# A change to a kernel

A Trainium2 kernel in raw Bass. Each change is traced through the code before it is run; then its result is given, and at the end why.

## The inputs

From the reference program:

~~~python
D_MODEL = 1024
BATCH = 1
SEQ = 256
DEPTH = 2
N_MEM = 256
A_HEADS = 4
A_QK_DIM = 64
A_V_DIM = 2 * A_QK_DIM
A_QK_COLS = A_HEADS * 2 * A_QK_DIM
A_WIDTH = A_HEADS * A_V_DIM
POOL_WINDOWS = (2, 4, 8, 16)
POOL_GROUPS = len(POOL_WINDOWS)
POOL_GROUP_DIM = (D_MODEL // 2) // POOL_GROUPS
POOL_WIDTH = POOL_GROUPS * POOL_GROUP_DIM
EVEN_IN = 2 * A_QK_COLS + A_WIDTH + POOL_WIDTH
EVEN_MIX = A_WIDTH + POOL_WIDTH
CONV_WIDTH = 3
CONV_DIM = D_MODEL
X_HEADS = 4
X_HEAD_DIM = D_MODEL // X_HEADS
D_FF = 4 * D_MODEL
REL_BUCKETS = 32
REL_MAX_EXACT = REL_BUCKETS // 2
REL_MAX_DIST = 128
Q_BLOCK = 128
N_EVEN = (DEPTH + 1) // 2
N_ODD = DEPTH // 2
EPS = 1e-6
DEPTH_2 = 1
FOX_HEADS = 8
FOX_HEAD_DIM = 64
FOX_WIDTH = FOX_HEADS * FOX_HEAD_DIM
RET_HEADS = 4
RET_HEAD_DIM = 128
RET_WIDTH = RET_HEADS * RET_HEAD_DIM
MIX_WIDTH = FOX_WIDTH + RET_WIDTH
D_FF_2 = 4 * D_MODEL
RET_CHUNK = 128
ROPE_BASE = 10000.0
N_MOD = 6
IN_COLS = 4 * FOX_WIDTH + FOX_HEADS + 4 * RET_WIDTH
def setup_inputs(seed=0):
    out = dict(first_inputs(seed))
    for name, value in second_inputs(seed + 1).items():
        if name != "x":
            out[name + "_2"] = value
    return out
def setup_inputs(seed=0):
    import zlib
    import numpy as np
    out = dict(_drawn_inputs(seed))
    spreads = {}
    factors = {'mem_norm_g': 8.0,
     'norm_xattn_g': 8.0,
     'final_norm_g': 2.728,
     'lambda_q1': 8.0,
     'subln_g': 4.621,
     'q_norm_gain_2': 8.0,
     'k_norm_gain_2': 8.0,
     'fox_out_gain_2': 30.102,
     'ret_out_gain_2': 27.244}
    for name, (base, spread) in spreads.items():
        noise = np.random.default_rng([zlib.crc32(name.encode()), seed]).standard_normal(out[name].shape)
        drawn = base * np.exp(spread * noise) if base else spread * noise
        out[name] = __import__('jax').numpy.asarray(drawn.astype(out[name].dtype))
    for name, factor in factors.items():
        out[name] = (out[name] * factor).astype(out[name].dtype)
    return out
~~~

## The kernel

This version passes the check below. Parts that the changes do not touch are left out, as marked.

~~~python
from contextlib import ExitStack
import math
import numpy as np
import concourse.bass as bass
from concourse import mybir
F32 = mybir.dt.float32
F32R = mybir.dt.float32r
BF16 = mybir.dt.bfloat16
ALU = mybir.AluOpType
ACT = mybir.ActivationFunctionType
AX_X = mybir.AxisListType.X
P = 128
D = 1024
S = 256
T = S // P
KC = D // P
NB = 512
HC = KC // 2
HALF = HC * NB
# ... lines 20 to 35 left out
SECTIONS = [
# ... lines 37 to 55 left out
    ("fq", _blocks("in2", [0])),
# ... lines 57 to 65 left out
UNIT = {}
# ... lines 67 to 69 left out
    UNIT[_name] = len(UNITS)
# ... lines 71 to 86 left out
def split_count(p):
    return HC * (p + 1) if p < 2 else 2 * HC + p - 1
# ... lines 89 to 103 left out
def constants():
# ... lines 105 to 124 left out
    c["second"] = np.concatenate([tri] + tables, axis=1).astype(f)
# ... lines 126 to 142 left out
def program(nc, ctx, d, out):
# ... lines 144 to 149 left out
    raw = sb("raw", [P, RING, HC, NB])
    hi = sb("hi", [P, RING, HC, NB], F32R)
    lo = sb("lo", [P, RING, HC, NB], F32R)
# ... lines 153 to 156 left out
    with nc.sbuf_tensor("mt", [P, KC, 2, S], F32R) as mt:
# ... lines 158 to 162 left out
    work = sb("work", [P, 11264])
# ... lines 164 to 205 left out
    bucket_m, rel, bias_row = w(10368, 384), w(10752, 4), w(10756, 384)
# ... lines 207 to 222 left out
    def squares_of(x, t):
        return head_sq[:, t, :] if x in ("fk", "fq") else out_sq
# ... lines 225 to 240 left out
    row_dram = nc.dram_tensor("bias_row_store", (4, 384), F32, kind="Internal").ap()
    rows_dram = nc.dram_tensor("bias_rows", (4, P, 384), F32, kind="Internal").ap()
    landed = [sem(f"half_landed{n}") for n in range(RING)]
    chunk_landed = [sem(f"first_chunks_landed{n}") for n in range(HC)]
# ... lines 245 to 253 left out
    bias_stored, out_stored = sem("bias_stored"), sem("out_stored")
# ... lines 255 to 267 left out
    x_hi = signal("first_rows_hi", range(HC))
# ... lines 269 to 307 left out
    HEAD_TILES = [(x, t) for x in ("fk", "fq", "fo", "ro") for t in range(T)]
# ... lines 309 to 335 left out
    def fill(label):
        return fills[label][1]
    def read(label):
        n, _, k = fills[label]
        return freed[n], k
    def free(label):
        return freed[fills[label][0]], 1
    def bank(label):
        return ps[:, fills[label][0], :]
# ... lines 345 to 359 left out
    def _(pe):
        XT, YT_, MT = (xt_hi, xt_lo, xt), (yt_hi, yt_lo), (mt_hi, mt_lo, mt)
# ... lines 362 to 372 left out
        def used(mm, u, b, label=None):
            p = POS[(u, b)]
            mm.then_inc(half_used, 1)
            if label is not None:
                n, _, k = fills[label]
                fills[label] = (n, (half_used, p + 1), k)
        def need(u, b):
            pe.wait_ge(lo_ready, split_count(POS[(u, b)]))
        def wait_all(waits):
            for wait in waits:
                pe.wait_ge(*wait)
        def unit_w(u, x, banks, waits=((), ()), hooks={}):
            for b in range(2):
                slot = POS[(u, b)] % RING
                for j in range(4):
                    if (b, j) in hooks:
                        hooks[b, j]()
                    if j == 0:
                        need(u, b)
                        wait_all(waits[b])
                    if b == 0 and j % 2 == 0:
                        claim(banks[j // 2], ("u", u, j // 2))
                    o = ps[:, banks[j // 2], (j % 2) * S:(j % 2 + 1) * S]
                    for k in range(HC):
                        c = b * HC + k
                        for n, (xs, ws) in enumerate(((x[0], hi), (x[0], lo), (x[1], hi))):
                            mm = pe.matmul(o, ws[:, slot, k, j * P:(j + 1) * P], xs[:, c, :],
                                           start=(c == 0 and n == 0 and j % 2 == 0),
                                           stop=(c == KC - 1 and n == 2), skip_group_check=True)
                    if b == 1 and j == 1:
                        filled_by(mm, ("u", u, 0))
                used(mm, u, b, ("u", u, 1) if b else None)
        def unit_m(u, x, banks, waits=((), ()), hooks={}):
            def upper(b, j):
                if b == 0:
                    claim(banks[j], ("u", u, j))
                for k in range(HC):
                    mm = pe.matmul(ps[:, banks[j], :], hi[:, POS[(u, b)] % RING, k, j * P:(j + 1) * P],
                                   flat(x[2][:, b * HC + k]), start=(b == 0 and k == 0),
                                   stop=(b == 1 and k == HC - 1), skip_group_check=True)
                return mm
            def lower(b, j):
                for k in range(HC):
                    mm = pe.matmul(ps[:, banks[j], 0:S], lo[:, POS[(u, b)] % RING, k, j * P:(j + 1) * P],
                                   x[0][:, b * HC + k, :], start=False, stop=False, skip_group_check=True)
                return mm
            for b, parts in ((0, (upper, lower)), (1, (lower, upper))):
                for part in parts:
                    for j in range(4):
                        if part is parts[0]:
# ... lines 423 to 429 stand in the diff
                            filled_by(mm, ("u", u, j))
                used(mm, u, b, ("u", u, 3) if b else None)
        def tile_half(u, b, x, t, n, first, last, hooks={}, key=None, lower=None):
            slot = POS[(u, b)] % RING
            for k in range(HC):
                if key + (k,) in hooks:
                    hooks[key + (k,)]()
                c = b * HC + k
                for i, (xs, ws) in enumerate(((x[0], hi), (x[0], lo), (x[1], hi))):
                    if lower is not None and k == 0 and i == 2:
                        pe.wait_ge(*lower)
                    mm = pe.matmul(ps[:, n, :], xs[:, c, t * P:(t + 1) * P], ws[:, slot, k, :],
                                   start=(first and k == 0 and i == 0), stop=(last and k == HC - 1 and i == 2),
                                   skip_group_check=True)
            return mm
        def unit_x(u, x, banks, norm=None, hooks={}):
            for t in range(T):
                for b in range(2):
                    if (t, b) in hooks:
                        hooks[t, b]()
                    if u > 0 or t > 0 or b > 0:
                        need(u, b)
                    if norm is not None:
                        pe.wait_ge(*turned_hi.at((norm, t, b)))
                    if b == 0:
                        claim(banks[t], ("u", u, t))
                    mm = tile_half(u, b, x, t, banks[t], b == 0, b == 1, hooks, (t, b),
                                   None if norm is None else read((norm, t, b)))
                    if t == 0 and b == 1:
                        filled_by(mm, ("u", u, 0))
                    if t == 1:
                        used(mm, u, b, ("u", u, 1) if b else None)
        def pair(u, waits=((), ()), hooks={}, first=True, last=True):
            for n in range(2):
                need(u + n, 0)
                wait_all(waits[0])
                for t in range(T):
                    if (0, n, t) in hooks:
                        hooks[0, n, t]()
                    if first:
                        claim(2 * t + n, ("pair", u, n, t))
                    mm = tile_half(u + n, 0, YT_, t, 2 * t + n, first, False, hooks, (0, n, t))
                used(mm, u + n, 0)
            for t in range(T):
                for n in range(2):
# ... lines 475 to 477 left out
                    if (1, n, t) in hooks:
                        hooks[1, n, t]()
                    mm = tile_half(u + n, 1, YT_, t, 2 * t + n, False, last, hooks, (1, n, t))
# ... lines 481 to 486 left out
        def transposes(n, t):
            pe.wait_ge(*normed.at((n, t)))
            for j in range(2):
                o = claim(turn_bank(t, j), (n, t, j))
                for k in range(HC):
                    c = j * HC + k
                    mm = pe.transpose(o[:, k * P:(k + 1) * P], hn[:, t, c * P:(c + 1) * P], ident[:, :])
                filled_by(mm, (n, t, j))
        def transposes_by_half(n, t):
            for j in range(2):
                pe.wait_ge(*rows_ready.at((n, t, j)))
                o = claim(turn_bank(t, j), (n, t, j))
                for k in range(HC):
                    c = j * HC + k
# ... lines 501 to 510 left out
        def turn_probs(grp, e, heads, tiles, part=0, n=6):
            o = claim(n, ("t", grp, part))
            for i, (a, b) in enumerate([(a, b) for a in heads for b in tiles]):
                mm = pe.transpose(o[:, i * P:(i + 1) * P], e[:, a, b * P:(b + 1) * P], ident[:, :])
            filled_by(mm, ("t", grp, part))
# ... lines 516 to 521 left out
        def bias_rows():
            pe.wait_ge(loaded["rel"], 32)
            o = claim(6, "bias_row")
            filled_by(pe.matmul(o[0:4, 0:384], rel[0:BUCKETS, :], bucket_m[0:BUCKETS, :], start=True, stop=True),
                      "bias_row")
        def first_rows(t):
            pe.wait_ge(loaded[f"x{t}"], 16)
            for n in range(HC):
# ... lines 530 to 536 left out
        def first_unit(u):
            for c in range(KC):
                b, k = c // HC, c % HC
# ... lines 540 to 551 left out
                if k == HC - 1:
# ... lines 553 to 575 left out
        unit_w(UNIT["l0_q"], XT, (2, 3))
        unit_w(UNIT["l0_k"], XT, (0, 1), hooks={(0, 2): key_scales})
# ... lines 578 to 599 left out
        unit_x(UNIT["l0_v"], XT, (2, 3),
               hooks={(0, 1): turn("mem")[0], (1, 0): turn("mem")[1], (1, 1): pooled})
# ... lines 602 to 648 left out
        diff_scores(0)()
        unit_w(kv0, MT, (0, 1), split("mem"), {(0, 2): diff_scores(1), (1, 1): diff_turn(0)})
        unit_w(kv0 + 1, MT, (2, 3), hooks={(0, 0): diff_scores(2), (0, 1): diff_values(0), (0, 2): diff_turn(1),
                                           (1, 0): diff_scores(3), (1, 1): diff_values(1), (1, 3): diff_turn(2)})
        unit_x(kv0 + 2, MT, (0, 1), hooks={(0, 1): diff_turn(3), (0, 1, 2): diff_values(2), (1, 0): diff_values(3),
                                           (1, 1): diff_rows_turned(0)})
        unit_x(kv0 + 3, MT, (2, 3), hooks={(0, 1): diff_rows_turned(1)})
        pair(UNIT["l0_out"], ((yt_ready.at(("pool", 1)),), (read(("do", 0)), read(("do", 1)))))
        def cross(x):
            u, uo = UNIT["q" + x[1]], UNIT["o" + x[1]]
            def keys(c):
                return kx[:, c, :] if x == "x1" and c < 4 else kv_k[:, c, :]
            def scores(hd):
                for n in range(2):
                    pe.wait_ge(*read(("u", u + hd // 2, 2 * (hd % 2) + n)))
                o = claim(4 + hd % 2, ("s", (x, hd)))
                for t in range(T):
                    for dc in range(2):
                        c = 2 * hd + dc
                        mm = pe.matmul(o[:, t * S:(t + 1) * S], cq_t[:, c, t * P:(t + 1) * P], keys(c),
                                       start=(dc == 0), stop=(dc == 1), skip_group_check=True)
                filled_by(mm, ("s", (x, hd)))
            def turns(hd):
                pe.wait_ge(*probs_ready.at((x, hd)))
                e = cut(hn[:, hd // 2, (hd % 2) * NB:(hd % 2 + 1) * NB], 2)
                o = claim(6 + hd % 2, ("t", (x, hd)))
                for mt in range(2):
                    for t in range(T):
                        mm = pe.transpose(o[:, (2 * mt + t) * P:(2 * mt + t + 1) * P],
                                          e[:, t, mt * P:(mt + 1) * P], ident[:, :])
                filled_by(mm, ("t", (x, hd)))
            def values(hd):
                pe.wait_ge(*read(("t", (x, hd))))
                n = 6 + hd % 2 if hd < 2 else 4 + hd % 2
                o = claim(n, ("o", (x, hd)))
                for dc in range(2):
                    c = 2 * hd + dc
                    for mt in range(2):
                        mm = pe.matmul(o[:, dc * S:(dc + 1) * S], kv_v[:, mt, c * P:(c + 1) * P],
                                       flat(p_t[:, hd % 2, 2 * mt:2 * mt + 2, :]),
                                       start=(mt == 0), stop=(mt == 1), skip_group_check=True)
                filled_by(mm, ("o", (x, hd)))
            def both(f, a, b):
                def run():
                    f(a)
# ... lines 694 to 700 stand in the diff
            waits = ((read(("o", (x, 0))), read(("o", (x, 1)))), None)
            return uo, waits, hooks, x
        def cross_out(x, more={}):
            uo, waits, hooks, _ = cross(x)
            late = [("o", (x, 2)), ("o", (x, 3))]
            def late_heads():
                for label in late:
                    pe.wait_ge(*read(label))
            pair(uo, (waits[0], ()), {**hooks, (1, 0, 0): late_heads, **more})
        def mlp(m, n, by_tile=False, late={}):
            u0 = UNIT[f"mlp{m}"]
            def hidden_turned(t):
                pe.wait_ge(*hid_sq.at((m, 0, 0, t)))
                o = claim(4 + t, ("hid", m, t))
                for k in range(HC):
                    mm = pe.transpose(o[:, k * P:(k + 1) * P], hn[:, t, k * P:(k + 1) * P], ident[:, :])
                filled_by(mm, ("hid", m, t))
            for j in range(4):
                u = u0 + 4 * j
                w0, w1 = ((hid_ready.at((m, j, c)),) if (m, j, c) not in BY_TILE else None for c in range(2))
# ... lines 721 to 729 stand in the diff
                    unit_m(u + 1, XT, range(4, 8))
                else:
                    unit_m(u, XT, range(4, 8))
                    unit_m(u + 1, XT, range(4, 8))
                pair(u + 2, (w0, w1), late if j == 3 else {}, first=(j == 0), last=(j == 3))
        pair_late = (1, 1, 1, 2)
        def filler_w(name, n):
            unit_w(UNIT[name], MT, (0, 1), hooks={(0, 2): turn(n)[0], (1, 0): turn(n)[1]})
        def filler_x(name, n):
            unit_x(UNIT[name], MT, (0, 1), hooks={(0, 1): turn(n)[0], (1, 0): turn(n)[1]})
        filler_w("kv1a", "x0")
        cross_out("x0")
        filler_w("kv1b", "mlp0")
        mlp(0, "mlp0")
        filler_x("kv1c", "mix1")
        for n in range(6):
            if n % 3 == 0:
                unit_m(UNIT["conv"] + n, XT, (2, 3, 0, 1), split("mix1") if n == 0 else ((), ()),
                       {(1, 0): mod_turn(0, 7)} if n == 3 else {})
            else:
                unit_w(UNIT["conv"] + n, XT, (4, 5) if n % 3 == 1 else (6, 7))
        pair(UNIT["conv_out"], ((yt_ready.at(("conv", 0)),), (yt_ready.at(("conv", 1)),)))
        filler_x("kv1d", "x1")
        cross_out("x1", {pair_late: lambda: transposes("mlp1", 0)})
        mlp(1, "mlp1", by_tile=True, late={(1, 1, 1, 3): lambda: transposes_by_half("mix2", 0)})
        unit_x(UNIT["fk"], XT, (0, 1), "mix2", {(1, 0): lambda: transposes_by_half("mix2", 1)})
        pe.wait_ge(*ff_ready.at(0))
        pe.wait_ge(pad_set, 2)
        o = claim(4, "ff")
        for c in range(KC):
            for n, (xs, ws) in enumerate(((xt_hi, ff_hi), (xt_hi, ff_lo), (xt_lo, ff_hi))):
                mm = pe.matmul(o[:, 0:S], ws[:, 8 * c:8 * c + P], xs[:, c, :], start=(c == 0 and n == 0),
                               stop=(c == KC - 1 and n == 2), skip_group_check=True)
        filled_by(mm, "ff")
        def forget_turned():
            pe.wait_ge(*lf_step.at("l"))
            o = claim(5, "lf")
            for t in range(T):
                mm = pe.transpose(o[:, t * 8:(t + 1) * 8], lf_z[0:8, t * P:(t + 1) * P], ident[0:8, 0:8])
            filled_by(mm, "lf")
        def forget_sums():
            pe.wait_ge(loaded["const2"], 16)
            pe.wait_ge(*read("lf"))
            o = claim(6, "cum")
            lf0, lf1 = lf_nat[:, 0:8], lf_nat[:, 8:16]
# ... lines 775 to 781 stand in the diff
                if x == "fk":
                    pe.wait_ge(*read("cum"))
                else:
                    pe.wait_ge(*ones_set.at(0))
                for i in range(2):
                    o = claim(b + i, ("aug", x, t, i))
                    for k in range(4):
                        mm = pe.transpose(o[0:65, k * P:(k + 1) * P], src[:, t, 4 * i + k, :], ident[:, :])
                    filled_by(mm, ("aug", x, t, i))
            return run
        unit_x(UNIT["fv"], XT, (0, 1), hooks={(0, 1): aug_turned("fk", k_aug, 0, 4), (1, 0): aug_turned("fk", k_aug, 1, 6),
                                              (1, 1): aug_turned("fq", q_aug, 0, 4)})
        aug_turned("fq", q_aug, 1, 6)()
        def fox_scores(g, b):
            qt, heads = (0, range(4 * g, 4 * g + 4)) if g < 2 else (1, range(2 * (g - 2), 2 * (g - 2) + 2))
            nk = P * (qt + 1)
            def run():
                for i in range(2):
                    for t in range(qt + 1):
                        pe.wait_ge(*read(("aug", "fk", t, i)))
                    pe.wait_ge(*read(("aug", "fq", qt, i)))
                o = claim(b, ("fs", g))
                for i, hd in enumerate(heads):
                    pe.matmul(o[:, i * nk:(i + 1) * nk], fq_t[0:65, hd, qt * P:(qt + 1) * P], fk_t[0:65, hd, 0:nk],
                              start=(i == 0), stop=False, skip_group_check=True)
                for i, hd in enumerate(heads):
                    mm = pe.matmul(o[:, i * nk + qt * P:(i + 1) * nk], ident_bf[:, :], mask_bf[:, :],
                                   start=False, stop=True, skip_group_check=True)
                filled_by(mm, ("fs", g))
            return run
        def together(*runs):
            def run():
                for r in runs:
                    r()
            return run
        unit_x(UNIT["rq"], XT, (2, 3), hooks={(0, 0): together(fox_scores(0, 4), fox_scores(1, 5)),
                                              (0, 1): together(fox_scores(2, 6), fox_scores(3, 7)),
                                              (1, 1): together(fox_scores(4, 4), fox_scores(5, 5))})
        def fox_turned(n, b):
            def run():
                for g in ((0, 1) if n < 2 else (2 + n - 2,)):
                    pe.wait_ge(*read(("fs", g)))
                o = claim(b, ("et", n))
                for k in range(4):
                    if n < 2:
# ... lines 827 to 855 left out
        unit_x(UNIT["rk"], XT, (0, 1), hooks={(0, 0): together(fox_turned(0, 6), fox_turned(1, 7)),
# ... lines 857 to 860 left out
        unit_x(UNIT["rv"], XT, (2, 3), hooks={(0, 0): fox_turned(5, 6), (0, 1): fox_values(1, 7), (1, 0): mod_turn(1, 6),
# ... lines 862 to 872 left out
        unit_x(UNIT["fog"], XT, (0, 1), hooks={(0, 1): together(*rk_turned), (1, 0): together(ret_scores(0), ret_scores(1)),
# ... lines 874 to 889 left out
        unit_x(UNIT["rg"], XT, (2, 3), hooks={(0, 1): together(ret_values(0, 4), ret_values(1, 5)),
# ... lines 891 to 899 left out
    def _(sp):
        for t in range(T):
            sp.dma_start(h[:, t, :], d["x"][t * P:(t + 1) * P, :]).then_inc(loaded[f"x{t}"], 16)
        for p, (u, b) in enumerate(ORDER[0:2]):
            for n in range(2):
                ks = slice(2 * n, 2 * n + 2)
                sp.dma_start(raw[:, p, ks], d["weights"][2 * u + b][:, ks]).then_inc(chunk_landed[2 * p + n], 16)
# ... lines 907 to 923 left out
    def _(act):
# ... lines 925 to 932 left out
        def hi_chunk(p, k):
            halves[0] = p + 1
            act.wait_ge(chunk_landed[2 * p + k // 2], 16)
            act.activation(hi[:, p, k], raw[:, p, k], ACT.Copy).then_inc(hi_ready, 1)
        def first_hi(n):
            label = ("mix0", n)
            act.wait_ge(*fill(label))
            for k in range(2):
                c = 2 * n + k
                op = act.activation(xt_hi[:, c, :], cut(bank(label), 2)[:, k, :], ACT.Copy, scale=gain_col[:, c:c + 1])
            op.then_inc(*x_hi.up(n))
        def hi_half(p):
# ... lines 945 to 949 left out
            if ORDER[p][0] - UNIT["out2"] in (0, 1):
                gains = "retg" if ORDER[p][1] else "foxg"
                for k in range(HC):
                    ins = act.activation(hi[:, p % RING, k], raw[:, p % RING, k], ACT.Copy, scale=col(gains, k))
                ins.then_inc(hi_ready, 1)
            elif ORDER[p][0] - UNIT["l0_out"] in (0, 1) and ORDER[p][1] == 1:
                act.wait_ge(*subln_ready.at(0))
                act.activation(hi[:, p % RING], raw[:, p % RING], ACT.Copy, scale=col("subln")).then_inc(hi_ready, 1)
            elif ORDER[p][0] in QUERIES:
                act.activation(hi[:, p % RING], raw[:, p % RING], ACT.Copy, scale=1.0 / 16).then_inc(hi_ready, 1)
            else:
                act.activation(hi[:, p % RING], raw[:, p % RING], ACT.Copy).then_inc(hi_ready, 1)
        def hi_in_pieces(p, name):
# ... lines 963 to 966 left out
            act.activation(hi[:, p % RING, 0:2], raw[:, p % RING, 0:2], ACT.Copy).then_inc(*hi_piece.up(name))
            act.activation(hi[:, p % RING, 2:4], raw[:, p % RING, 2:4], ACT.Copy).then_inc(hi_ready, 1)
# ... lines 969 to 971 left out
        def copy0(u, dst, mid=None, scale=None):
            refill(u, 0)
            if mid is not None:
# ... lines 975 to 978 left out
            (act.activation(dst, src, ACT.Copy) if scale is None else act.activation(dst, src, ACT.Copy, scale=scale))\
                .then_inc(*free(("u", u, 0)))
            refill(u, 1)
        def low_parts(u, dst, parts=range(2)):
            for n in parts:
# ... lines 984 to 987 left out
                act.activation(dst[:, 2 * n:2 * n + 2, :], ps[:, b0:b0 + 2, S:NB], ACT.Copy)\
                    .then_inc(*low_kept.up((u, n)))
        def keep_low(u, dst):
            refill(u, 0)
            low_parts(u, dst)
            refill(u, 1)
        def stream(u):
            refill(u, 0)
            refill(u, 1)
        def sum_squares(n, t, b, src):
            c = 2 * stat_tiles.index((n, t)) + b
            junk = late[:, (2 * t + b) * NB:(2 * t + b + 1) * NB] if n == "mlp2" else hn[:, t, b * NB:(b + 1) * NB]
            act.activation(junk, src[:, b * NB:(b + 1) * NB], ACT.Square, scale=1.0 / 32,
                           accum_out=stat[:, c:c + 1]).then_inc(*squares.up((n, t, b)))
        def residual_squares(n, u, t):
            for b in range(2):
                act.wait_ge(*read(("u", u + b, t)))
                sum_squares(n, t, b, h[:, t, :])
        def turned_hi_part(n, t, j, dst):
            act.wait_ge(*fill((n, t, j)))
            act.activation(dst[:, j * HC:(j + 1) * HC, t * P:(t + 1) * P], cut(bank((n, t, j)), HC),
                           ACT.Copy).then_inc(*turned_hi.up((n, t, j)))
        def turned_hi_parts(n, t, dst):
            for j in range(2):
                turned_hi_part(n, t, j, dst)
        def keep_turned(grp, dst, part=0):
            label = ("t", grp, part)
            act.wait_ge(*fill(label))
            n = dst.shape[1]
            act.activation(dst, cut(bank(label), 4)[:, 0:n, :], ACT.Copy).then_inc(*free(label))
        def mod_kept(n):
            act.wait_ge(*fill(("mod", n)))
            act.activation(mod_t[n], bank(("mod", n))[0:24, 0:P], ACT.Copy).then_inc(*free(("mod", n)))
        def split_hi(label, dst, src, *wait):
            act.wait_ge(*wait)
            act.activation(dst, src, ACT.Copy).then_inc(*yt_hi_ready.up(label))
        act.dma_start(ident[:, :], d["ident"]).then_inc(loaded["ident"], 16)
        act.dma_start(gain_rows, d["gains"][0].rearrange("(c p) -> c p", c=KC)).then_inc(loaded["gain_mix0"], 16)
        act.dma_start(bucket_m[0:BUCKETS, :], d["bucket"]).then_inc(loaded["rel"], 16)
        act.dma_start(rel[0:BUCKETS, :], d["rel_bias"]).then_inc(loaded["rel"], 16)
        act.wait_ge(*fill("gain_col"))
        act.activation(gain_col[:, :], bank("gain_col")[:, 0:KC], ACT.Copy).then_inc(*free("gain_col"))
        act.wait_ge(*read("gain_col"))
        first_hi(0)
        for c in range(KC):
            hi_chunk(c // HC, c % HC)
            if c % 2 and c + 1 < KC:
# ... lines 1035 to 1042 stand in the diff
            for b in range(2):
                sum_squares("mix0", t, b, h[:, t, :])
# ... lines 1045 to 1050 stand in the diff
        first_rstd = stat_tiles.index(("mix0", 0))
        copy0(UNIT["l0_u"], u_nat[:, 0, :], lambda: act.wait_ge(*rstd_done.at(("mix0", 0))),
              rstd[:, first_rstd:first_rstd + 1])
        copy0(UNIT["l0_q"], q_t[:, 0:2, :])
        act.wait_ge(*fill("key_scale"))
        act.activation(key_scale, bank("key_scale")[:, 0:S], ACT.Copy).then_inc(*free("key_scale"))
        act.wait_ge(loaded["mem"], 32)
        for t in range(T):
            for b in range(2):
                sum_squares("mem", t, b, mem_rows[:, t, :])
        stream(UNIT["l0_k"])
        for b in range(2):
            act.wait_ge(*fill(("pool_t", b)))
            act.activation(pool_t[:, 2 * b:2 * b + 2, :], cut(bank(("pool_t", b)), 2), ACT.Copy)\
                .then_inc(*free(("pool_t", b)))
        for n in range(2):
            act.wait_ge(*read(("u", UNIT["l0_k"], n)))
        turned_hi_parts("mem", 0, mt_hi)
        turned_hi_parts("mem", 1, mt_hi)
        act.wait_ge(*fill(("u", UNIT["l0_v"], 0)))
        act.activation(v_nat[:, 0, :], bank(("u", UNIT["l0_v"], 0)), ACT.Copy,
                       scale=rstd[:, first_rstd:first_rstd + 1]).then_inc(*free(("u", UNIT["l0_v"], 0)))
        for b in range(2):
            label = ("pool_y", b)
            act.wait_ge(*fill(label))
            for a in range(2):
                g = 2 * b + a
                ins = act.activation(pool_y[:, g, :], cut(bank(label), 2)[:, a, :], ACT.Copy,
                                     scale=col("pool_scale", g))
            ins.then_inc(*free(label))
            split_hi(("pool", b), yt_hi[:, 2 * b:2 * b + 2, :], pool_y[:, 2 * b:2 * b + 2, :],
                     *read(label))
        def diff_exps(g):
            nk = P * (g % 2 + 1)
            e = hn[:, g % 2, :].rearrange("p (s a k) -> p s a k", s=2, a=2)
            act.wait_ge(*shift_ready.at(("d", g)))
            for s in range(2):
                for a in range(2):
                    n = 4 * g + 2 * s + a
                    ins = act.activation(e[:, s, a, 0:nk], e[:, s, a, 0:nk], ACT.Exp, bias=shift[:, n:n + 1],
                                         accum_out=total[:, n:n + 1])
            ins.then_inc(*diff_exp.up(g))
        def diff_keep(g):
            keep_turned(("d", g), a_t[:, g % 2, 0:2 * (g % 2 + 1), :])
        def diff_squares(hg):
            label = ("o", ("d", hg))
            act.wait_ge(*fill(label))
            act.activation(diff_sq[:, hg, :], bank(label), ACT.Square, scale=P ** -0.5).then_inc(*diff_squared.up(hg))
        def diff_hi(hg):
            split_hi(("diff", hg), yt_hi[:, 4 + 2 * hg:6 + 2 * hg, :], cut(bank(("do", hg)), 2), *fill(("do", hg)))
        kv0 = UNIT["kv0"]
        refill(UNIT["l0_v"], 0)
        diff_exps(0)
        refill(UNIT["l0_v"], 1)
        diff_exps(1)
        diff_keep(0)
        copy0(kv0, kv_k[:, 0:2, :])
        diff_exps(2)
        diff_keep(1)
# ... lines 1110 to 1114 left out
        act.activation(kv_k[:, 4:6, :], cut(bank(("u", kv0 + 1, 0)), 2), ACT.Copy).then_inc(*free(("u", kv0 + 1, 0)))
# ... lines 1116 to 1134 left out
        def boundary_by_tile(n, u, m):
# ... lines 1136 to 1148 left out
            for t in range(T):
# ... lines 1150 to 1156 left out
                act.activation(yt_hi[:, 0:4, t * P:(t + 1) * P], cut(bank(("hid", m, t)), 4), ACT.Copy)\
                    .then_inc(*hid_hi_tile.up((m, 0, 0, t)))
            refill(v, 1)
        def cross(x):
# ... lines 1161 to 1169 left out
            def keep(hd):
                act.wait_ge(*fill(("t", (x, hd))))
                act.activation(p_t[:, hd % 2], cut(bank(("t", (x, hd))), 4), ACT.Copy).then_inc(*free(("t", (x, hd))))
# ... lines 1173 to 1193 left out
        def mlp(m, done=0):
            for j in range(4):
                u = UNIT[f"mlp{m}"] + 4 * j
                for c in range(2):
# ... lines 1198 to 1201 left out
                    act.activation(yt_hi[:, 4 * c:4 * c + 4, :], cut(hn[:, c, :], 4), ACT.Copy)\
# ... lines 1203 to 1235 left out
        act.activation(ff_hi[:, 0:64], ff_raw, ACT.Copy).then_inc(*ff_hi_ready.up(0))
# ... lines 1237 to 1258 left out
        for t in range(T):
            act.wait_ge(*fin_r.at(("1", t)))
            act.activation(h[:, t, :], hgn[:, t, :], ACT.Copy, scale=rstd[:, 14 + t:15 + t]).then_inc(*h_scaled.up(t))
# ... lines 1262 to 1280 left out
        head_squares("fq", 0, ("u", UNIT["fq"], 0), 64)
        act.wait_ge(*fill("lf"))
        act.activation(lf_nat, bank("lf")[:, 0:16], ACT.Copy).then_inc(*free("lf"))
        head_squares("fq", 1, ("u", UNIT["fq"], 1), 64)
        refill(UNIT["fq"], 0)
        def aug_kept(t):
            act.wait_ge(*gk_ready.at(0))
            for i in range(2):
                label = ("aug", "fk", t, i)
                act.wait_ge(*fill(label))
                act.activation(fk_t[0:65, 4 * i:4 * i + 4, t * P:(t + 1) * P], cut(bank(label)[0:65], 4), ACT.Copy,
                               scale=gk[0:65, :]).then_inc(*free(label))
        aug_kept(0)
        refill(UNIT["fq"], 1)
        aug_kept(1)
        def tile_copy(u, t, dst):
            label = ("u", UNIT[u], t)
            act.wait_ge(*fill(label))
            act.activation(dst, bank(label), ACT.Copy).then_inc(*free(label))
# ... lines 1300 to 1310 left out
        def fox_kept(n):
# ... lines 1312 to 1314 left out
            act.activation(dst, cut(bank(label), 4), ACT.Copy).then_inc(*free(label))
# ... lines 1316 to 1336 left out
        def rope_kept(x, t, dst):
            label = ("rt", x, t)
            act.wait_ge(*fill(label))
            act.activation(dst[:, :, t * P:(t + 1) * P], cut(bank(label), 4), ACT.Copy).then_inc(*free(label))
# ... lines 1341 to 1373 left out
    def _(dve):
        steps = [0]
        halves = [0]
        def step(ins, wait=True):
# ... lines 1378 to 1381 left out
        def lo_chunk(p, k):
            halves[0] = p + 1
            dve.wait_ge(hi_ready, HC * p + k + 1)
# ... lines 1385 to 1393 left out
        def lo_half(p):
# ... lines 1395 to 1397 left out
            if ORDER[p][0] - UNIT["out2"] in (0, 1):
                gains = "retg" if ORDER[p][1] else "foxg"
                for k in range(HC):
# ... lines 1401 to 1417 left out
        def lo_piece(p, ks, name):
            assert p == halves[0]
            if ks[1] < HC:
# ... lines 1421 to 1427 left out
            if ks[1] < HC:
# ... lines 1429 to 1434 left out
        def copy1(u, dst, mid=None, scale=None):
            refill(u, 0)
            if mid is not None:
# ... lines 1438 to 1441 left out
            (dve.tensor_copy(dst, src) if scale is None else dve.tensor_scalar(dst, src, scale, None, ALU.mult))\
                .then_inc(*free(("u", u, 1)))
            refill(u, 1)
        def sums(u, dst, parts=range(4)):
            for n in parts:
# ... lines 1447 to 1474 left out
        def turned_lo_part(n, t, j, dst, upper):
            dve.wait_ge(*turned_hi.at((n, t, j)))
            part = (slice(None), slice(j * HC, (j + 1) * HC), slice(t * P, (t + 1) * P))
            dve.tensor_tensor(dst[part], cut(bank((n, t, j)), HC), upper[part].bitcast(F32),
                              ALU.subtract).then_inc(*free((n, t, j)))
        def turned_lo_parts(n, t, dst, upper):
            for j in range(2):
                turned_lo_part(n, t, j, dst, upper)
        def split_lo(label, part, src):
            dve.wait_ge(*yt_hi_ready.at(label))
            dve.tensor_tensor(yt_lo[part], src, yt_hi[part].bitcast(F32), ALU.subtract)\
# ... lines 1486 to 1491 left out
        for c in range(KC):
            lo_chunk(c // HC, c % HC)
# ... lines 1494 to 1533 left out
        for b in range(2):
            part = (slice(None), slice(2 * b, 2 * b + 2), slice(None))
            split_lo(("pool", b), part, pool_y[part])
# ... lines 1537 to 1585 left out
        def diff_lo(hg):
            part = (slice(None), slice(4 + 2 * hg, 6 + 2 * hg), slice(None))
            dve.wait_ge(*yt_hi_ready.at(("diff", hg)))
            dve.tensor_tensor(yt_lo[part], cut(bank(("do", hg)), 2), yt_hi[part].bitcast(F32), ALU.subtract)\
# ... lines 1590 to 1682 left out
        def boundary_by_tile(n, u, m):
# ... lines 1684 to 1701 left out
            for t in range(T):
# ... lines 1703 to 1710 left out
                part = (slice(None), slice(0, 4), slice(t * P, (t + 1) * P))
                dve.tensor_tensor(yt_lo[part], cut(bank(("hid", m, t)), 4), yt_hi[part].bitcast(F32), ALU.subtract)\
                    .then_inc(*free(("hid", m, t)))
            refill(v, 1)
        def cross(x):
# ... lines 1716 to 1730 left out
            def out_lo(hd):
                part = (slice(None), slice(2 * hd, 2 * hd + 2), slice(None))
                dve.wait_ge(*yt_hi_ready.at((x, hd)))
                dve.tensor_tensor(yt_lo[part], cut(bank(("o", (x, hd))), 2), yt_hi[part].bitcast(F32), ALU.subtract)\
# ... lines 1735 to 1761 left out
        def mlp(m):
            for j in range(4):
                u = UNIT[f"mlp{m}"] + 4 * j
                for c in range(2):
# ... lines 1766 to 1775 left out
                    part = yt_lo[:, 4 * c:4 * c + 4, :]
                    dve.tensor_tensor(part, cut(r, 4), yt_hi[:, 4 * c:4 * c + 4, :].bitcast(F32), ALU.subtract)\
# ... lines 1778 to 1923 left out
        head_means("fq", 0)
        by_head("fq", 0, ("u", UNIT["fq"], 0), q_aug[:, 0, :, 0:64])
        dve.wait_ge(*fill("cum"))
        dve.tensor_scalar(k_aug[:, :, :, 64], cut(bank("cum")[:, 0:16], 2), -1.0, None, ALU.mult).then_inc(*free("cum"))
        head_means("fq", 1)
        by_head("fq", 1, ("u", UNIT["fq"], 1), q_aug[:, 1, :, 0:64])
        stream_after("fq")
        def aug_kept(t):
            for i in range(2):
                label = ("aug", "fq", t, i)
# ... lines 1934 to 1998 left out
        def mixed_lo(x, t):
            c = 0 if x == "fo" else 4
            part = (slice(None), slice(c, c + 4), slice(t * P, (t + 1) * P))
            dve.wait_ge(*yt_hi_ready.at(("mixed", x, t)))
            dve.tensor_tensor(yt_lo[part], cut(bank(("mixed", x, t)), 4), yt_hi[part].bitcast(F32), ALU.subtract)\
# ... lines 2004 to 2006 left out
            decay(a)
        gate_mix("fo", 0, fo_nat, 0)
        gate_mix("fo", 1, fo_nat, 0)
        refill(UNIT["fog"], 0)
        head_means("ro", 0)
        by_head("ro", 0, ("no", "ro", 0), cut(ro_nat[:, 0, :], 4))
        head_means("ro", 1)
        by_head("ro", 1, ("no", "ro", 1), cut(ro_nat[:, 1, :], 4))
        mixed_lo("fo", 0)
        mixed_lo("fo", 1)
        refill(UNIT["fog"], 1)
        gate_mix("ro", 0, ro_nat, NB)
        gate_mix("ro", 1, ro_nat, NB)
        refill(UNIT["rg"], 0)
        mixed_lo("ro", 0)
        refill(UNIT["rg"], 1)
        mixed_lo("ro", 1)
        u = UNIT["out2"]
        for name in ("gate_m", "scale_f", "shift_f"):
            dve.wait_ge(loaded[name], 16)
        boundary_by_tile("mlp2", u, 2)
        dve.wait_ge(loaded["gate_f"], 16)
        mlp(2)
        for t in range(T):
            for n in range(2):
                gate_residual(UNIT["mlp2"] + 14, n, t, gate_f_row, "mlp2")
                add_gated(UNIT["mlp2"] + 14, n, t, "mlp2")
    @block.gpsimd
    def _(gp):
        gp.memset(mask_bf[:, :], 0.0).then_inc(set_up, 1)
        gp.memset(power[:, :], -0.5).then_inc(set_up, 1)
        def load_gain(n):
            g = GAINS.index(n)
            gp.dma_start(gain, d["gains"][g:g + 1, :].to_broadcast((P, D))).then_inc(loaded["gain_" + n], 16)
        def root(n, t):
            c = stat_tiles.index((n, t))
            gp.wait_ge(*squares.at((n, t, 1)))
            gp.tensor_scalar(stat[:, 2 * c:2 * c + 1], stat[:, 2 * c:2 * c + 1], stat[:, 2 * c + 1:2 * c + 2], EPS,
                             ALU.add, ALU.add).then_inc(*mean_done.up((n, t)))
            gp.wait_ge(*mean_done.at((n, t)))
            gp.tensor_tensor(rstd[:, c:c + 1], stat[:, 2 * c:2 * c + 1], power[:, :], ALU.pow)\
                .then_inc(*rstd_done.up((n, t)))
        def roots(n):
            for t in range(T):
                root(n, t)
# ... lines 2052 to 2063 stand in the diff
        gp.dma_start(rows_dram, copies).then_inc(bias_stored, 16)
        gp.wait_ge(set_up, 2)
        gp.affine_select(out=mask_bf[:, :], in_=mask_bf[:, :], compare_op=ALU.is_ge, fill=NEG, base=0,
                         pattern=[[-1, P]], channel_multiplier=1).then_inc(set_up, 1)
        gp.wait_ge(loaded["ident"], 16)
        gp.tensor_copy(ident_bf[:, :], ident[:, :]).then_inc(set_up, 1)
        roots("mem")
        gp.wait_ge(bias_stored, 32)
        for dst, offset, n in ((bias1, P - 1, S), (bias0, S - 1, P)):
            src = bass.AP(tensor=rows_dram.tensor, offset=offset, ap=[[383, P], [384 * P, 4], [1, n]])
            gp.dma_start(dst, src).then_inc(loaded["bias"], 16)
        next_gain("mem", "x0")
        gp.wait_ge(loaded["bias"], 32)
        gp.affine_select(out=bias1[:, :, P:S], in_=bias1[:, :, P:S], compare_op=ALU.is_ge, fill=NEG, base=0,
                         pattern=[[0, 4], [-1, P]], channel_multiplier=1).then_inc(*bias_masked.up(0))
        gp.affine_select(out=bias0, in_=bias0, compare_op=ALU.is_ge, fill=NEG, base=0,
                         pattern=[[0, 4], [-1, P]], channel_multiplier=1).then_inc(*bias_masked.up(1))
        gp.wait_ge(*read(("s", ("d", 3), 1)))
        gp.dma_start(c_act, d["c"].to_broadcast((P, D))).then_inc(loaded["c"], 16)
        def diff_roots(hg):
            m, n = head_inv[:, 4 * hg:4 * hg + 4], diff_r[:, 4 * hg:4 * hg + 4]
            gp.wait_ge(*diff_mean.at(hg))
            gp.tensor_scalar(m, m, EPS, None, ALU.add).then_inc(*diff_eps.up(hg))
            gp.wait_ge(*diff_eps.at(hg))
            gp.tensor_tensor(n, m, power[:, :].to_broadcast((P, 4)), ALU.pow).then_inc(*diff_root.up(hg))
        for hg in range(2):
            diff_roots(hg)
        roots("x0")
        next_gain("x0", "mlp0")
        def ada_load(n):
            if n % 8 == 0:
                gp.wait_ge(*fill(("o", ("x" + str(n // 8), 3))))
            if n:
                gp.wait_ge(ada_used, n)
            gp.dma_start(flat(ada), d["w_ada"][n]).then_inc(ada_landed, 16)
        ada_load(0)
        roots("mlp0")
        next_gain("mlp0", "mix1")
        for n in range(1, 8):
            ada_load(n)
        roots("mix1")
        next_gain("mix1", "x1")
        gp.wait_ge(*read(("mod", 0)))
        gp.dma_start(mod_dram[0:24, :], mod_t[0]).then_inc(mod_stored, 16)
        roots("x1")
# ... lines 2109 to 2116 left out
        gp.dma_start(w(10240, 512), d["second"]).then_inc(loaded["const2"], 16)
# ... lines 2118 to 2170 left out
def kernel(**inputs):
# ... lines 2172 to 2185 left out
    stream = stream.reshape(NH, HC, P, NB).transpose(0, 2, 1, 3)
# ... lines 2187 to 2217 left out
~~~

## The check

Each version is built for the chip and then run in the instruction-level simulator with its race detector on. The run must end, and the outputs must be finite and agree with the reference within bounds. A version can fail by a data race, a semaphore race, a deadlock, NaN or inf, wrong values, a read of memory that it has not written, or a refusal by the build. The simulator fills memory that was never written with NaN and refuses most reads of bytes that still belong to an earlier tile.

## Change 1, to the kernel above

~~~diff
--- before.py
+++ after.py
@@ -423,7 +423,7 @@
                             if j == 0:
                                 need(u, b)
                                 wait_all(waits[b])
-                        if part is parts[j // 2] and (b, j) in hooks:
+                        if part is upper and (b, j) in hooks:
                             hooks[b, j]()
                         mm = part(b, j)
                         if b == 1 and part is upper and j < 3:
@@ -694,7 +694,7 @@
                     f(b)
                 return run
             unit_m(u, XT, (2, 3, 0, 1), split(x))
-            unit_m(u + 1, XT, (2, 3, 0, 1), hooks={(0, 2): both(scores, 0, 1), (1, 1): both(turns, 0, 1),
+            unit_m(u + 1, XT, (2, 3, 0, 1), hooks={(0, 3): both(scores, 0, 1), (1, 0): both(turns, 0, 1),
                                                    (1, 3): both(values, 0, 1)})
             scores(2)
             hooks = {(0, 0, 0, 1): lambda: scores(3), (0, 1, 0): both(turns, 2, 3), (0, 1, 1): both(values, 2, 3)}
@@ -721,9 +721,9 @@
                 if j == 0 and by_tile:
                     second = ({(0, 1, 3): lambda: transposes_by_half(n, 1)} if m == 2 else
                               {(0, 1, 2): lambda: transposes(n, 1)})
-                    transposes_late = {**second, (1, 1): lambda: hidden_turned(0)}
+                    transposes_late = {**second, (1, 1, 2) if m == 2 else (1, 1): lambda: hidden_turned(0)}
                     unit_x(u, XT, (0, 1), n, transposes_late)
-                    unit_m(u + 1, XT, (2, 3, 6, 7), hooks={(0, 1): lambda: hidden_turned(1)})
+                    unit_m(u + 1, XT, (2, 3, 6, 7), hooks={(0, 2): lambda: hidden_turned(1)})
                     w0 = (read(("hid", m, 0)), read(("hid", m, 1)))
                 elif j == 0:
                     unit_m(u, XT, range(4, 8), split(n))
@@ -775,7 +775,7 @@
             pe.matmul(o[:, 0:8], tri_m, lf0, start=True, stop=True, skip_group_check=True)
             pe.matmul(o[:, 8:16], tri_m[:, P - 1:P].to_broadcast((P, P)), lf0, start=True, stop=False, skip_group_check=True)
             filled_by(pe.matmul(o[:, 8:16], tri_m, lf1, start=False, stop=True, skip_group_check=True), "cum")
-        unit_x(UNIT["fq"], XT, (2, 3), hooks={(1, 0): forget_turned, (1, 1): forget_sums})
+        unit_x(UNIT["fq"], XT, (2, 3), hooks={(1, 0, 1): forget_turned, (1, 1): forget_sums})
         def aug_turned(x, src, t, b):
             def run():
                 pe.wait_ge(*read(("u", UNIT[x], t)))
@@ -1035,8 +1035,6 @@
                 first_hi((c + 1) // 2)
         for k in range(2, RING):
             hi_half(k)
-        act.wait_ge(*fill("bias_row"))
-        act.activation(bias_row[0:4, :], bank("bias_row")[0:4, 0:384], ACT.Copy).then_inc(*free("bias_row"))
         act.dma_start(gain, d["gains"][1:2, :].to_broadcast((P, D))).then_inc(loaded["gain_mem"], 16)
         for t in range(T):
             act.wait_ge(loaded[f"x{t}"], 16)
@@ -1045,6 +1043,8 @@
         act.wait_ge(loaded["ident"], 16)
         for pad in (ff_hi, ff_lo):
             act.activation(pad[:, 64:], ident[:, 0:120], ACT.Copy).then_inc(pad_set, 1)
+        act.wait_ge(*fill("bias_row"))
+        act.activation(bias_row[0:4, :], bank("bias_row")[0:4, 0:384], ACT.Copy).then_inc(*free("bias_row"))
         act.wait_ge(*lam_sums.at(1))
         for n in range(2):
             act.activation(lam[:, 2 + n:3 + n], lam[:, n:n + 1], ACT.Exp).then_inc(*lam_exp.up(n))
@@ -1059,6 +1059,7 @@
             for b in range(2):
                 sum_squares("mem", t, b, mem_rows[:, t, :])
         stream(UNIT["l0_k"])
+        act.wait_ge(bias_stored, 16)
         for b in range(2):
             act.wait_ge(*fill(("pool_t", b)))
             act.activation(pool_t[:, 2 * b:2 * b + 2, :], cut(bank(("pool_t", b)), 2), ACT.Copy)\
@@ -2052,12 +2053,13 @@
         def next_gain(last, n):
             gp.wait_ge(*normed.at((last, T - 1)))
             load_gain(n)
-        gp.wait_ge(*read("bias_row"))
-        gp.dma_start(row_dram, bias_row[0:4, :]).then_inc(bias_stored, 16)
+        gp.wait_ge(chunk_landed[HC - 1], 16)
         gp.dma_start(cols[:, :], d["cols"]).then_inc(loaded["consts"], 16)
         gp.dma_start(lam_in, d["lam"].to_broadcast((P, 4, 64))).then_inc(loaded["lam"], 16)
         for t in range(T):
             gp.dma_start(mem_rows[:, t, :], d["mem"][t * P:(t + 1) * P, :]).then_inc(loaded["mem"], 16)
+        gp.wait_ge(*read("bias_row"))
+        gp.dma_start(row_dram, bias_row[0:4, :]).then_inc(bias_stored, 16)
         roots("mix0")
         gp.wait_ge(bias_stored, 16)
         copies = bass.AP(tensor=row_dram.tensor, offset=0, ap=[[384, 4], [0, P], [1, 384]])
~~~

### Trace

1. Hunks, in order.
 a. `unit_m`: hooks fire on `part is upper` instead of `parts[j // 2]`.
 b. `cross`: `scores` moves (0,2)→(0,3) and `turns` (1,1)→(1,0); banks 4-7.
 c. `mlp`: `hidden_turned(0)` gets key (1,1,2) when m==2; `hidden_turned(1)` moves (0,1)→(0,2); banks 4, 5.
 d. fq unit: `forget_turned` moves (1,0)→(1,0,1); bank 5.
 e, f. ACT: the `bias_row` copy out of bank 6 moves below the mix0 squares and the pad copies.
 g. ACT: new `act.wait_ge(bias_stored, 16)` before the `pool_t` copies.
 h. GpSimd: new wait `chunk_landed[3] >= 16`; the `bias_row` wait and the `row_dram` DMA move below the cols, lam and mem DMAs.

2. Hook positions (a). b=0 runs upper, then lower; b=1 runs lower, then upper. The nesting of the hook line is half hidden; it is read at the level of `if part is parts[0]`. The old rule fired j=0,1 in the first part and j=2,3 in the second. Cross: `scores` moves from b=0 lower j=2 to b=0 upper j=3, which is earlier. `turns` moves from lower j=1 to upper j=0 of b=1, which is later. `values` at (1,3) was in parts[1]=upper and stays. Conv `mod_turn(0, 7)` at (1,0) moves from lower j=0 to upper j=0. Each key fires once.

3. Can the earlier `scores(0/1)` deadlock? They wait `read(("u", u, 0..3))`. Claims of u+1 on banks 2, 3, 0 (j=0..2) already precede the hook, and the claim of bank 1 follows directly. If `claim` waits for the previous fill's free, these are the same frees; its body is left out. `need(u+1, 0)` precedes both positions. The order scores, turns, values holds, so banks 6/7 are claimed by `turns` before `values`, and `values` waits `read(("t", (x, hd)))`.

4. Hunk c. `tile_half` tests `key + (k,)` with key (1,1), so (1,1,2) fires at k=2, inside the bank-1 group, and writes bank 4. The Trainium skill, "PSUM — Partial Sum Buffer", says a first matmul clears bits only in its own bank, so bank 1 keeps accumulating. `hidden_turned` waits `hid_sq.at((m,0,0,0))`, fed by `filled_by(mm, ("u", u, 0))` at t=0, b=1, already issued. `hidden_turned(1)` at upper j=2 writes bank 5, outside (2,3,6,7). Both hooks only move later.

5. Hunk d. (1,0,1) fires at t=1, b=0, k=1, before `forget_sums` at (1,1), so label "lf" exists when `read("lf")` is traced. Bank 5 differs from the open bank 3, and `pe.wait_ge(*lf_step.at("l"))` travels with the hook.

6. Hunks e, f. ACT now waits x loads and ident before `fill("bias_row")`; those are DMAs independent of PE. The place where PE calls `bias_rows` and the next claim of bank 6 are left out. `pad_set` is waited by PE at "ff", far later. After the copy ACT waits `lam_sums`; lam is now issued before GpSimd's `read("bias_row")` wait, so no cycle forms there.

7. Is `bias_stored >= 16` ambiguous? Increments: `row_dram` DMA +16, then `rows_dram` DMA +16, issued only after `gp.wait_ge(bias_stored, 16)`. The Trainium skill, "DMA: Bandwidth & Descriptors", warns about two DMAs in flight on one semaphore. Here the second cannot start before the first reaches 16, so ACT's wait at 16 always means the first has landed.

8. Why hunk g exists: `gp.wait_ge(*read("bias_row"))` and the DMA formerly preceded the mem DMAs that ACT awaits at `loaded["mem"], 32`. `bias_row` is `w(10756, 384)`, words 10756-11139 of `work`. Whether `pool_t` overlaps it is left out; if so, the new wait orders the write after the DMA's read. The old chain ordered only the issue of `row_dram`, plus the read of `rel` and `bucket_m` by PE before the mem, cols and lam writes.

9. Lost ordering in h: the cols, lam_in and mem_rows DMAs no longer follow PE's read of `bucket_m` (10368-10751) and `rel` (10752-10755). The addresses of those destinations are left out. `w(10240, 512)` overlaps `bucket_m`, but its DMA comes much later on GpSimd, still after `read("bias_row")`.

10. Deadlock in h? `chunk_landed[2*p+n]` at p=1, n=1 is index 3, incremented once by 16 from SP with no wait before it. `roots("mix0")` now follows `read("bias_row")`, freed by ACT before its wait on `rstd_done.at(("mix0", 0))`, and ACT's squares precede both. For g, the `row_dram` DMA needs only that free, earlier in ACT's stream.

11. Weighing. No printed line yields a fault. The riskiest changes are the `pool_t` write against the delayed `row_dram` read, closed by `act.wait_ge(bias_stored, 16)`, and the early mem/lam/cols DMAs, whose addresses are unseen. A pass is forecast.

Verdict before the run: it passes the check (chance of passing: 80 in 100).

### Result

The version passed the check. It also gave the right result on a Trainium2 chip.

## Why change 1 passed

A near version failed with a data race:

~~~text
RaceCondition: Single-core race (core 0)
WRITE(work) without proper synchronization with prior op READ(work) that updates bias_stored to 16, but this WRITE only waited on bias_stored >= 0. The prior op is SDMA packets on SWDGE queue 0 (qPoolDynamic) engines 0,1,2,3 (#4 on engine 0).
Prior Instruction I-9689 :  PL DMACopy wait:S[bank_freed6]>=2 out=[dt.float32@bias_row_store_set:[[384, 4], [1, 384]]] in=[dt.float32@work_set+10756:[[11264, 4], [1, 384]]] queue=qPoolDynamic mode=Copy oob_is_err=True cce_op=AluOpType.bypass single_packet=False ant_dge_precooked=False  update:S[bias_stored]+=16
[cut]
~~~

From that version to this one:

~~~diff
--- before.py
+++ after.py
@@ -1060,4 +1060,5 @@
                 sum_squares("mem", t, b, mem_rows[:, t, :])
         stream(UNIT["l0_k"])
+        act.wait_ge(bias_stored, 16)
         for b in range(2):
             act.wait_ge(*fill(("pool_t", b)))
~~~

The weak spot is `bias_row = w(10756, 384)` in `work`, read by `gp.dma_start(row_dram, bias_row[0:4, :]).then_inc(bias_stored, 16)`. The message shows this read as I-9689: `work_set+10756`, 4 rows of 384, on `qPoolDynamic`. It names a WRITE(work) that "only waited on bias_stored >= 0". The writer is cut off; it is likely the ACT copy into `pool_t`, which stands just below the one line that differs.

Before the change this DMA was issued ahead of the `mem_rows` DMAs, and ACT waits `loaded["mem"], 32` before the `pool_t` copies. The Trainium skill, "DMA: Bandwidth & Descriptors", says that all 16 engines post on a GpSimd DMA, and that when a later descriptor completes on one engine's queue, an earlier one has finished reading. That likely protected the old code.

The change moves the DMA below the mem loads, so the mem wait no longer covers it. `act.wait_ge(bias_stored, 16)` replaces that cover. The rule, from the message and the same page, is that the DMA's full count releases its source here. The count is unambiguous, because the `rows_dram` DMA is issued only after `gp.wait_ge(bias_stored, 16)`. The near version on a chip: not run.

The trace in hindsight. Steps 7 and 8 decided it, and step 11 named the right line.

Step 8 is false in "ordered only the issue of `row_dram`". By the skill's same-queue rule, ACT's `loaded["mem"], 32` also implied that the earlier `row_dram` DMA had finished reading `bias_row`.

Step 8 left the `pool_t` overlap open; the near version's race makes it likely. Step 9 rested on unprinted addresses for cols, lam_in and mem_rows; the detector reported no race there. Step 2 is false in "half hidden": the listing prints `if part is parts[0]:` and the diff prints all the lines up to the hook, which stands at that same level. Steps 3, 4 and 6 rested on left-out lines (`claim`, the producer of `hid_sq`, the call of `bias_rows`); the run ended without deadlock.

To carry over. When a DMA that reads a shared scratch buffer moves below other DMAs of its queue, find the later writers of those bytes that waited only on those other DMAs. Order each such writer after the moved DMA's own full semaphore count or, on GpSimd's queue, after that of a DMA issued behind it.
